# A change to a kernel

A Trainium2 kernel in raw Bass. Each change is traced through the code before it is run; then its result is given, and at the end why.

## The inputs

From the reference program:

~~~python
D_MODEL = 1024
BATCH = 1
SEQ = 1024
DEPTH = 1
N_MIXERS = 3
NORM_EPS = 1e-6
L2_EPS = 1e-6
BRANCH = 2 * D_MODEL
GDN_DK = 128
GDN_HEADS = D_MODEL // GDN_DK
GDN_DV = BRANCH // GDN_HEADS
GDN_QK = GDN_HEADS * GDN_DK
GDN_V = GDN_HEADS * GDN_DV
GDN_CONV = 4
GDN_CHUNK = 64
GDN_SPLITS = (GDN_QK, GDN_QK, GDN_V, GDN_V, GDN_HEADS, GDN_HEADS)
GDN_IN = sum(GDN_SPLITS)
HGRN_DK = 128
HGRN_HEADS = D_MODEL // HGRN_DK
HGRN_DV = BRANCH // HGRN_HEADS
HGRN_F = HGRN_HEADS * HGRN_DK
HGRN_V = HGRN_HEADS * HGRN_DV
HGRN_CHUNK = 16
HGRN_SPLITS = (HGRN_F, HGRN_F, HGRN_V, HGRN_V)
HGRN_IN = sum(HGRN_SPLITS)
RWKV_DH = 64
RWKV_HEADS = BRANCH // RWKV_DH
RWKV_DECAY_LORA = 64
RWKV_AAA_LORA = 64
RWKV_SPLITS = (BRANCH, BRANCH, BRANCH, BRANCH, RWKV_DECAY_LORA, RWKV_AAA_LORA)
RWKV_IN = sum(RWKV_SPLITS)
RWKV_GN_EPS = RWKV_DH * 1e-5
N_GDN = (DEPTH + N_MIXERS - 1) // N_MIXERS
N_HGRN = (DEPTH + N_MIXERS - 2) // N_MIXERS
N_RWKV = DEPTH // N_MIXERS
def setup_inputs(seed: int = 0) -> dict:
    key = jax.random.key(seed)
    ks = iter(jax.random.split(key, 32))
    nrm = lambda shape, s: jax.random.normal(next(ks), shape, jnp.float32) * s
    uni = lambda shape, lo, hi: jax.random.uniform(next(ks), shape, jnp.float32, lo, hi)
    D = D_MODEL
    dt = jnp.exp(uni((N_GDN, GDN_HEADS), float(np.log(1e-3)), float(np.log(1e-1))))
    return {
        "x": nrm((BATCH, SEQ, D), 1.0),
        "c": nrm((BATCH, D), 1.0),
        "ada_w": nrm((DEPTH, D, 3 * D), 0.5 * D ** -0.5),
        "ada_b": nrm((DEPTH, 3 * D), 0.1),
        "norm_w": 1.0 + nrm((DEPTH, D), 0.02),
        "gdn_w_in": nrm((N_GDN, D, GDN_IN), D ** -0.5),
        "gdn_conv_w": nrm((N_GDN, GDN_CONV, 2 * GDN_QK + GDN_V), GDN_CONV ** -0.5),
        "gdn_a_log": jnp.log(uni((N_GDN, GDN_HEADS), 1.0, 16.0)),
        "gdn_dt_bias": dt + jnp.log(-jnp.expm1(-dt)),
        "gdn_norm_w": 1.0 + nrm((N_GDN, GDN_DV), 0.02),
        "gdn_w_out": nrm((N_GDN, GDN_V, D), GDN_V ** -0.5),
        "hgrn_w_in": nrm((N_HGRN, D, HGRN_IN), D ** -0.5),
        "hgrn_lb_logits": nrm((DEPTH, HGRN_F), 0.1),
        "hgrn_norm_w": 1.0 + nrm((N_HGRN, HGRN_DV), 0.02),
        "hgrn_w_out": nrm((N_HGRN, HGRN_V, D), HGRN_V ** -0.5),
        "rwkv_w_in": nrm((N_RWKV, D, RWKV_IN), D ** -0.5),
        "rwkv_mu": uni((N_RWKV, RWKV_IN), 0.0, 1.0),
        "rwkv_w0": uni((N_RWKV, BRANCH), -6.0, -1.0),
        "rwkv_w_lora_up": nrm((N_RWKV, RWKV_DECAY_LORA, BRANCH), 0.5 * RWKV_DECAY_LORA ** -0.5),
        "rwkv_a0": nrm((N_RWKV, BRANCH), 0.1),
        "rwkv_a_lora_up": nrm((N_RWKV, RWKV_AAA_LORA, BRANCH), 0.5 * RWKV_AAA_LORA ** -0.5),
        "rwkv_k_k": 0.85 + nrm((N_RWKV, BRANCH), 0.02),
        "rwkv_k_a": 1.0 + nrm((N_RWKV, BRANCH), 0.02),
        "rwkv_r_k": nrm((N_RWKV, RWKV_HEADS, RWKV_DH), 0.1),
        "rwkv_ln_w": 1.0 + nrm((N_RWKV, BRANCH), 0.02),
        "rwkv_ln_b": nrm((N_RWKV, BRANCH), 0.02),
        "rwkv_w_out": nrm((N_RWKV, BRANCH, D), BRANCH ** -0.5),
        "final_norm_w": 1.0 + nrm((D,), 0.02),
    }
def setup_inputs(seed=0):
    import zlib
    import numpy as np
    out = dict(_drawn_inputs(seed))
    spreads = {}
    factors = {'norm_w': 8.0, 'gdn_norm_w': 8.0, 'final_norm_w': 3.112}
    for name, (base, spread) in spreads.items():
        noise = np.random.default_rng([zlib.crc32(name.encode()), seed]).standard_normal(out[name].shape)
        drawn = base * np.exp(spread * noise) if base else spread * noise
        out[name] = __import__('jax').numpy.asarray(drawn.astype(out[name].dtype))
    for name, factor in factors.items():
        out[name] = (out[name] * factor).astype(out[name].dtype)
    return out
~~~

## The kernel

This version passes the check below. Parts that the changes do not touch are left out, as marked.

~~~python
from contextlib import ExitStack
import concourse.bass as bass
from concourse import mybir
F32 = mybir.dt.float32
F32R = mybir.dt.float32r
ALU = mybir.AluOpType
ACT = mybir.ActivationFunctionType
P = 128
D_MODEL = 1024
SEQ = 1024
HEADS = 8
DK = 128
DV = 256
NORM_EPS = 1e-6
L2_EPS = 1e-6
KT = D_MODEL // P
UNITS = 2 * HEADS
HALF = SEQ // 2
NCH = HALF // P
TILES = SEQ // P
TAPS = 4
PIECES = 6
CONVED = 4
WTILES = 8
MM = 3 * KT
Z_OFF = 2 * HEADS * DK + HEADS * DV
V_OFF = 2 * HEADS * DK
BA_OFF = Z_OFF + HEADS * DV
BLK = 16
NBLK = P // BLK
def build(nc, x, c, ada_w, ada_b, norm_w, w_in, conv_w, a_log, dt_bias, gdn_norm_w, w_out,
          final_norm_w, out):
    ctx = ExitStack()
    with ctx:
        def sb(name, shape, dt=F32):
            return ctx.enter_context(nc.sbuf_tensor(name, shape, dt))
        def sem(name):
            return ctx.enter_context(nc.semaphore(name))
# ... lines 39 to 54 left out
        after = sb("after", [P, P])
# ... lines 56 to 79 left out
        small = sb("small", [P, 64])
        blk_id = sb("blk_id", [NBLK * NCH, BLK, BLK])
        state = sb("state", [P, DV])
        def part(at, n, **dims):
            v = work[:, at:at + n]
            return v.rearrange(dims.pop("to"), **dims) if dims else v
        fin = part(0, 2048, to="p (s d) -> p s d", s=2)
        cv = part(0, 2048, to="p (m t) -> p m t", m=4)
# ... lines 88 to 99 left out
        tm = part(11264, 512, to="p (c t) -> p c t", c=NCH)
        blk_n, blk_y, blk_tmp = (work[0:NBLK * NCH, o:o + BLK * BLK].rearrange("p (i j) -> p i j", i=BLK)
                                 for o in (9728, 9984, 3072))
        r_rhs = part(10240, 256)
# ... lines 104 to 108 left out
        junk = part(11776, 256)
        t_comp = part(3328, NCH * BLK, to="p (c t) -> p c t", c=NCH)
        junk_b = part(3392, P)
        ada_buf = part(0, 4096, to="p (s n) -> p s n", s=2)
# ... lines 113 to 124 left out
        bank = [ctx.enter_context(nc.psum_tensor(f"bank{i}", [P, 512], F32)) for i in range(8)]
        PER = dict(
# ... lines 127 to 140 left out
        S = {name: sem(name) for name in PER}
        MAKERS = dict(
# ... lines 143 to 177 left out
                                                    sem("fin_step"))
        def at(name, u, n):
            return PER[name] * (u + 1) + n
        def prime(eng, which):
            for name in MAKERS[which].split():
                eng.sem_inc(S[name], PER[name])
        def passed(eng, name, u, n):
            eng.wait_ge(S[name], at(name, u, n))
        def tile_landed(eng, u, k):
            eng.wait_ge(raw_in[k % 2], 16 * (4 * u + k // 2 + 1))
        x_v = x.rearrange("b (t p) d -> p (b t) d", p=P)
        out_v = out.rearrange("b (t p) d -> p (b t) d", p=P)
        ada_v = ada_w.rearrange("o (p k) n -> p (o k) n", k=KT)
        w_in_v = w_in.rearrange("o (k p) n -> p (o k) n", p=P)
        w_out_v = w_out.rearrange("o (h k p) n -> p (o h) k n", k=2, p=P)
        w_raw_k = w_raw[:, :, :].rearrange("p s (k n) -> p s k n", k=KT)
        h_hi_v = h_hi[:, :, :].rearrange("p k (s t) -> p k s t", s=2)
        h_lo_v = h_lo[:, :, :].rearrange("p k (s t) -> p k s t", s=2)
        y_v = y[:, :, :].rearrange("p (s c) d -> p s c d", s=2)
        blk_gap = BLK * (P + 1)
        n_dram = nc.dram_tensor("n_dram", (NCH * NBLK * blk_gap,), F32).ap()
        n_rows = bass.AP(n_dram.tensor, 0, [[P, P], [NBLK * blk_gap, NCH], [1, P]])
        n_blocks = bass.AP(n_dram.tensor, 0, [[blk_gap, NBLK * NCH], [P, BLK], [1, BLK]])
        t_dram = nc.dram_tensor("t_dram", (NBLK * NCH, BLK, BLK), F32).ap()
        t_rows = bass.AP(t_dram.tensor, 0, [[BLK, P], [P * BLK, NCH], [1, BLK]])
        def pairs(m, lv):
            return m.rearrange("p c (b q w) -> p c b q w", q=2, w=BLK << lv)
        def halves(b, lv, at=0):
            return b[:, at:at + NCH * 64].rearrange("p (c b w) -> p c b w", c=NCH, w=BLK << lv)
        FILL_A = ((6, 6, 4), (6, 6, 4), (4, 2, 2), (2, 2, 4))
        FILL_TAIL = (14, 10)
        START_A = 20
        START_B = START_A + sum(sum(f) for f in FILL_A) + sum(FILL_TAIL)
        FILL_MERGE = 6
        START_MERGE = PIECES * MM - 5 * FILL_MERGE
        START_T = START_MERGE - 4
        block = ctx.enter_context(nc.Block())
        @block.sync
        def _(sp):
            def load_tile(u, k, wait=None):
                slot = k % 2
                if wait is not None:
                    wait()
                head = u // 2
                if k < PIECES:
                    off = ((HEADS + head) * DK, head * DK, V_OFF + head * DV, V_OFF + P + head * DV,
                           Z_OFF + head * DV, Z_OFF + P + head * DV)[k]
                    src, dst = w_in_v[:, :, bass.ds(off, P)], w_raw_k[:, slot, :, :]
                else:
                    src, dst = w_out_v[:, head, k - PIECES, :], w_raw[:, slot, :]
                sp.dma_start(dst, src).then_inc(raw_in[slot], 16)
            def next_tile(u, k):
                if k < 2:
                    load_tile(u, k, lambda: sp.wait_ge(S["wo_lo_done"], 2 * u + k + 1))
                else:
                    load_tile(u, k, lambda: passed(sp, "w_lo_done", u, k - 1))
            def invert_out(u):
                passed(sp, "n_done", u, 1)
                sp.dma_start(n_rows, nmat).then_inc(n_stored, 16)
                sp.wait_ge(n_stored, 16 * (u + 1))
                passed(sp, "decay_mm", u, 1)
                sp.dma_start(blk_n[:, :, :], n_blocks).then_inc(blk_in, 16)
            def invert_back(u):
                passed(sp, "base_step", u, 2 * BLK - 1)
                sp.dma_start(t_dram, blk_y[:, :, :]).then_inc(t_stored, 16)
                sp.wait_ge(t_stored, 16 * (u + 1))
                sp.dma_start(t_comp, t_rows).then_inc(t_back, 16)
# ... lines 245 to 276 left out
            def phase_b(u, last=False):
                next_tile(u, 6)
                invert_back(u)
                next_tile(u, 7)
                if not last:
                    for k in range(4):
                        next_tile(u + 1, k)
# ... lines 284 to 298 left out
        def _(pe):
            prime(pe, "tensor")
            def project(u, first, last):
                for n in range(first, last):
                    m, r = divmod(n, MM)
                    k, part_no = divmod(r, 3)
                    if r == 0:
                        passed(pe, "w_lo_done", u, m + 1)
                        passed(pe, "evacuated", u, m - 1)
                    w, h = ((w_hi, h_hi_v), (w_hi, h_lo_v), (w_lo, h_hi_v))[part_no]
                    mm = nc.tensor.matmul(bank[m % 2][:, :], w[:, m % 2, k, :], h[:, k, u % 2, :],
                                          start=(r == 0), stop=(r == MM - 1))
                    if r == MM - 1:
                        mm.then_inc(S["projected"], 1)
            def turn_o(g, c):
                passed(pe, "o_scaled", g, c + 1)
                passed(pe, "qs_scaled", g, min(c + 2, 4))
                for m in range(2):
                    mm = nc.tensor.transpose(bank[3][:, m * P:(m + 1) * P], o_n[:, m * P:(m + 1) * P], ident[:, :])
                mm.then_inc(S["o_turned"], 1)
            def out_project(g, c, u, n):
                if c == 0 and n == 0:
                    passed(pe, "wo_lo_done", g, 2)
                    if u is not None:
                        passed(pe, "decay_exp", u, 1)
                if n == 0:
                    passed(pe, "og_lo_done", g, c + 1)
                    passed(pe, "y_added", g, c)
                for m in range(2):
                    for q, (a, w) in enumerate(((og_hi, wo_hi), (og_hi, wo_lo), (og_lo, wo_hi))):
                        mm = nc.tensor.matmul(bank[6 + n][:, :], a[:, m, :], w[:, m, n * 512:(n + 1) * 512],
                                              start=(m == 0 and q == 0), stop=(m == 1 and q == 2))
                if n == 1:
                    mm.then_inc(S["out_done"], 1)
            def decay_exponents(u):
                passed(pe, "g_after_done", u, 1)
                passed(pe, "attn_out", u, 0)
                nc.tensor.matmul(bank[7][:, :], upto[:, :], g_after.rearrange("p c t -> p (c t)"),
                                 start=True, stop=True).then_inc(S["decay_mm"], 1)
            def turn_k(u, which):
                passed(pe, "silu_done", u, 1)
                passed(pe, "merge_d_out" if which == 0 else "n_done", u, which)
                for c in range(NCH):
                    mm = nc.tensor.transpose(bank[5][:, c * P:(c + 1) * P], cv[:, 0, c * P:(c + 1) * P], ident[:, :])
                mm.then_inc(S["k_turned"], 1)
            def k_gram(u):
                passed(pe, "k_squared", u, 4)
                for c in range(NCH):
                    k_c = cv[:, 0, c * P:(c + 1) * P]
                    mm = nc.tensor.matmul(bank[5][:, c * P:(c + 1) * P], k_c, k_c, start=True, stop=True)
                mm.then_inc(S["kk_done"], 1)
            def phase_a(u, g):
                pos = [START_A]
                def fill(n):
                    if u is not None:
                        project(u, pos[0], pos[0] + n)
                        pos[0] += n
                for c in range(NCH):
                    passed(pe, "state_done", g, c + 1)
                    if c == 0:
                        passed(pe, "kq_done", g, 1)
                        passed(pe, "v_scaled", g, 4)
                    passed(pe, "o_done", g, c)
                    nc.tensor.matmul(bank[2][:, 0:DV], kq[:, 0, c * P:(c + 1) * P], state[:, :],
                                     start=True, stop=True).then_inc(S["ks_done"], 1)
                    passed(pe, "og_done", g, max(c - 1, 0))
                    nc.tensor.matmul(bank[3][:, 0:DV], kq[:, 1, c * P:(c + 1) * P], state[:, :],
                                     start=True, stop=True).then_inc(S["qs_done"], 1)
                    if c >= 2:
                        out_project(g, c - 2, u, 0)
                    fill(FILL_A[c][0])
                    if c == 0:
                        passed(pe, "merge_d_out", g, 3)
                    else:
                        passed(pe, "x_out", g, c)
                    passed(pe, "r_done", g, c + 1)
                    nc.tensor.matmul(bank[4][:, 0:DV], u_fin[:, c, :], r_rhs, start=True, stop=True
                                     ).then_inc(S["x_done"], 1)
                    if c == 2 and u is not None:
                        turn_k(u, 0)
                    if c >= 2:
                        out_project(g, c - 2, u, 1)
                    fill(FILL_A[c][1])
                    if c == 0 and u is not None:
                        decay_exponents(u)
                    passed(pe, "x_out", g, c + 1)
                    nc.tensor.matmul(bank[4][:, DV:2 * DV], kdec[:, c, :], xs, start=True, stop=True
                                     ).then_inc(S["kv_done"], 1)
                    if c == 0:
                        passed(pe, "attn_out", g, 1)
                    nc.tensor.matmul(bank[2][:, 0:DV], attn_t[:, c, :], xs, start=True, stop=True
                                     ).then_inc(S["av_done"], 1)
                    if c > 0:
                        turn_o(g, c - 1)
                    fill(FILL_A[c][2])
                    if c == 2 and u is not None:
                        k_gram(u)
                fill(FILL_TAIL[0])
                turn_o(g, NCH - 1)
                for n in range(2):
                    out_project(g, NCH - 2, u, n)
                fill(FILL_TAIL[1])
                for n in range(2):
                    out_project(g, NCH - 1, u, n)
            def phase_b(u, last=False):
                project(u, START_B, START_B + 6)
                passed(pe, "silu_done", u, 2)
                passed(pe, "x_out", u, 0)
                passed(pe, "state_done", u, 0)
                for c in range(NCH):
                    mm = nc.tensor.transpose(bank[4][:, c * P:(c + 1) * P], cv[:, 1, c * P:(c + 1) * P], ident[:, :])
                mm.then_inc(S["q_turned"], 1)
                turn_k(u, 1)
                passed(pe, "o_done", u, 0)
                for c in range(NCH):
                    mm = nc.tensor.matmul(bank[2][:, c * P:(c + 1) * P], cv[:, 1, c * P:(c + 1) * P],
                                          cv[:, 0, c * P:(c + 1) * P], start=True, stop=True)
                mm.then_inc(S["qk_done"], 1)
                project(u, START_B + 6, START_T)
                passed(pe, "t_done", u, 1)
                passed(pe, "q_squared", u, 4)
                for c in range(NCH):
                    mm = nc.tensor.transpose(bank[4][:, c * P:(c + 1) * P], tm[:, c, :], ident[:, :])
# ... lines 422 to 427 left out
                for lv in range(3):
# ... lines 429 to 443 left out
                    for c in range(NCH):
                        p_c = pairs(pm[:, lv, :, :], lv)[:, c, :, 1, :] if lv < 2 else pm_last[:, c, :]
                        out_c = halves(d_bank, lv, DV)[:, c, :, :] if lv < 2 else d_bank[:, DV + c * 64:DV + (c + 1) * 64]
                        mm = nc.tensor.matmul(out_c, tm[:, c, :], p_c, start=True, stop=True)
                    mm.then_inc(S["merge_d"], 1)
# ... lines 449 to 454 left out
                mm.then_inc(S["attn_turned"], 1)
                if not last:
                    project(u + 1, 0, START_A - 8)
                passed(pe, "silu_done", u, 4)
# ... lines 459 to 464 left out
                mm.then_inc(S["v_turned"], 1)
                if not last:
                    project(u + 1, START_A - 8, START_A)
            pe.wait_ge(rows_in, 64)
# ... lines 469 to 471 left out
            def turn_x(half, first, last):
                for k in range(first, last):
                    if half == 1 or k >= 4:
                        pe.wait_ge(h_done, 8 * half + k - 3)
                    for t in range(4):
                        mm = nc.tensor.transpose(bank[2 + k % 4][:, t * P:(t + 1) * P],
                                                 xn[:, t, k * P:(k + 1) * P], ident[:, :])
                    mm.then_inc(x_turned, 1)
# ... lines 480 to 495 left out
            for t in range(TILES):
                for k in range(KT):
                    for q, (h, w) in enumerate(((h_hi, wba_hi), (h_lo, wba_hi), (h_hi, wba_lo))):
                        mm = nc.tensor.matmul(bank[6][:, t * 16:(t + 1) * 16], h[:, k, t * P:(t + 1) * P],
                                              w[:, k, :], start=(k == 0 and q == 0), stop=(k == KT - 1 and q == 2))
            mm.then_inc(ba_mm, 1)
            project(0, 48, 72)
# ... lines 503 to 526 left out
        def _(act):
            prime(act, "scalar")
            def split_hi(u, k):
                if k < PIECES:
                    tile_landed(act, u, k)
                    passed(act, "projected", u, k - 1)
                    nc.scalar.activation(w_hi[:, k % 2, :, :], w_raw_k[:, k % 2, :, :], ACT.Copy
                                         ).then_inc(S["w_hi_done"], 1)
                else:
                    passed(act, "wo_gated", u, k - 5)
                    passed(act, "out_done", u, 0)
                    nc.scalar.activation(wo_hi[:, k - PIECES, :], w_raw[:, k % 2, :], ACT.Copy
                                         ).then_inc(S["wo_hi_done"], 1)
            def evacuate(u, m):
                passed(act, "projected", u, m + 1)
                if m < CONVED:
                    passed(act, "conv_done", u, m - 1)
                    nc.scalar.activation(pre[:, m % 2, 3:3 + HALF], bank[m % 2][:, :], ACT.Copy
                                         ).then_inc(S["evacuated"], 1)
                else:
                    passed(act, "silu_done", u, m - 1)
                    nc.scalar.activation(th[:, m % 2, :], bank[m % 2][:, :], ACT.Tanh, scale=0.5
# ... lines 549 to 552 left out
            def tanh(u, m):
                passed(act, "conv_done", u, m + 1)
                passed(act, "silu_done", u, m - 1)
                nc.scalar.activation(th[:, m % 2, :], cv[:, m, :], ACT.Tanh, scale=0.5
                                     ).then_inc(S["tanh_done"], 1)
            def og_high(g, c):
                passed(act, "og_done", g, c + 1)
                passed(act, "out_done", g, c)
                nc.scalar.activation(og_hi[:, :, :], og, ACT.Copy).then_inc(S["og_hi_done"], 1)
            def square_k(u):
                passed(act, "k_turned", u, 1)
                passed(act, "k_norm", u, 0)
                for c in range(NCH):
                    if c == 0:
                        passed(act, "q_squared", u, 0)
                    passed(act, "k_squared", u, c)
                    nc.scalar.activation(junk_b, bank[5][:, c * P:(c + 1) * P], ACT.Square,
                                         accum_out=st[:, c:c + 1]).then_inc(S["k_squared"], 1)
            def decay_exp(u):
                passed(act, "decay_mm", u, 1)
                passed(act, "attn_done", u, 0)
                nc.scalar.activation(decay.rearrange("p c t -> p (c t)"), bank[7][:, :], ACT.Exp
                                     ).then_inc(S["decay_exp"], 1)
            def phase_a(u, g):
                for c in range(NCH):
                    passed(act, "qs_done", g, c + 1)
                    passed(act, "o_done", g, c)
                    nc.scalar.activation(qss, bank[3][:, 0:DV], ACT.Identity, scale=e_gc[:, g, c:c + 1]
                                         ).then_inc(S["qs_scaled"], 1)
                    if u is not None and c == 0:
                        evacuate(u, 0)
                    passed(act, "x_done", g, c + 1)
                    passed(act, "av_done", g, c)
                    nc.scalar.activation(xs, bank[4][:, 0:DV], ACT.Copy).then_inc(S["x_out"], 1)
                    if u is not None:
                        if c == 0:
                            split_hi(u, 2)
                        elif c == 1:
                            tanh(u, 0)
                        elif c == 2:
                            square_k(u)
                    if c > 0:
                        og_high(g, c - 1)
                    passed(act, "o_done", g, c + 1)
                    passed(act, "o_mean", g, c)
                    passed(act, "o_squared", g, c)
                    nc.scalar.activation(junk, o_raw, ACT.Square, accum_out=oss[:, 0:1]
                                         ).then_inc(S["o_squared"], 1)
                    if u is not None:
                        if c == 0:
                            decay_exp(u)
                        elif c == 1:
                            evacuate(u, 1)
                            split_hi(u, 3)
                if u is not None:
                    tanh(u, 1)
                    evacuate(u, 2)
                og_high(g, NCH - 1)
                if u is not None:
                    split_hi(u, 4)
            def phase_b(u, last=False):
                passed(act, "q_turned", u, 1)
                passed(act, "q_norm", u, 0)
                for c in range(NCH):
                    if c == 0:
                        passed(act, "k_squared", u, 4)
                    passed(act, "q_squared", u, c)
                    nc.scalar.activation(junk_b, bank[4][:, c * P:(c + 1) * P], ACT.Square,
                                         accum_out=st[:, NCH + c:NCH + c + 1]).then_inc(S["q_squared"], 1)
                evacuate(u, 3)
                split_hi(u, 5)
                split_hi(u, 6)
                tanh(u, 2)
                passed(act, "t_turned", u, 1)
                nc.scalar.activation(u_fin.rearrange("p c t -> p (c t)"), bank[4][:, :], ACT.Copy
                                     ).then_inc(S["u_out"], 1)
                if not last:
                    split_hi(u + 1, 0)
                split_hi(u, 7)
                tanh(u, 3)
                evacuate(u, 4)
                evacuate(u, 5)
                if not last:
                    split_hi(u + 1, 1)
                passed(act, "attn_turned", u, 1)
                nc.scalar.activation(attn_t.rearrange("p c t -> p (c t)"), bank[7][:, :], ACT.Copy
                                     ).then_inc(S["attn_out"], 1)
                passed(act, "v_turned", u, 1)
                passed(act, "scalars_done", u, 1)
                for c in range(NCH):
                    nc.scalar.activation(vt[:, c, :], bank[2 + c // 2][:, (c % 2) * DV:(c % 2 + 1) * DV], ACT.Identity,
                                         scale=sc[:, 2, c:c + 1]).then_inc(S["v_scaled"], 1)
            act.wait_ge(c_in, 16)
            nc.scalar.activation(c_th[:, :], c_col[:, :], ACT.Tanh, scale=0.5).then_inc(c_step, 1)
            def square_x(half):
                act.wait_ge(x_in[half], 16)
                for t in range(4 * half, 4 * half + 4):
                    if t > 0:
                        act.wait_ge(x_squared, t)
                    nc.scalar.activation(hf.rearrange("p s t -> p (s t)"), y[:, t, :], ACT.Square,
                                         accum_out=xss[:, t:t + 1]).then_inc(x_squared, 1)
            def evacuate_h(half, first, last):
                for k in range(first, last):
                    n = 8 * half + k
                    act.wait_ge(x_turned, n + 1)
                    if n >= 2:
                        act.wait_ge(h_split, n - 1)
                    nc.scalar.activation(hf[:, k % 2, :], bank[2 + k % 4][:, :], ACT.Identity,
                                         bias=mod[:, k:k + 1], scale=mod[:, 8 + k:9 + k]).then_inc(h_done, 1)
# ... lines 662 to 701 left out
            for t in range(TILES):
                passed(act, "y_added", UNITS - 1, 4 if t >= 4 else 0)
                if t > 0:
                    act.wait_ge(fin_squared, t)
# ... lines 706 to 708 left out
        def _(dve):
            prime(dve, "vector")
            stt = nc.vector.scalar_tensor_tensor
            def convolve(u, m, taps=range(TAPS)):
                head = u // 2
                tile = (8 + head, head, 16 + 2 * head, 17 + 2 * head)[m]
                r = m % 2
                for j in taps:
                    tap = cw[:, bass.ds(tile + 32 * j, 1)]
                    if j == 0:
                        passed(dve, "evacuated", u, m + 1)
                        passed(dve, "qk_done" if m < 2 else "v_turned", u, 0)
                        if m == 0:
                            passed(dve, "kq_done", u, 0)
                        i = nc.vector.tensor_scalar(cv[:, m, :], pre[:, r, 0:HALF], tap, None, ALU.mult)
                    else:
                        passed(dve, "conv_step", u, 4 * m + j)
                        i = stt(out=cv[:, m, :], in0=pre[:, r, j:j + HALF], scalar=tap, in1=cv[:, m, :],
                                op0=ALU.mult, op1=ALU.add)
                    i.then_inc(S["conv_step"], 1)
                if taps[-1] == TAPS - 1:
                    nc.vector.tensor_scalar(tails[:, m, 0:3], pre[:, r, HALF:HALF + 3], even[:, bass.ds(u, 1)],
                                            None, ALU.mult)
                    passed(dve, "conv_step", u, 4 * m + 4)
                    nc.vector.tensor_copy(pre[:, r, 0:3], tails[:, (m + 2) % 4, 0:3]).then_inc(S["conv_done"], 1)
            def silu(u, m):
                passed(dve, "tanh_done", u, m + 1)
                if m < CONVED:
                    t = cv[:, m, :]
                else:
                    passed(dve, "evacuated", u, m + 1)
                    t = zt[:, m - 4, :]
                stt(out=t, in0=th[:, m % 2, :], scalar=1.0, in1=t, op0=ALU.add, op1=ALU.mult
                    ).then_inc(S["silu_done"], 1)
            def norm_o(g, c):
                passed(dve, "o_pow", g, c + 1)
                passed(dve, "o_turned", g, c)
                nc.vector.tensor_scalar(o_n, o_raw, oss[:, 2:3], sc[:, 4, c:c + 1], ALU.mult, ALU.mult
                                        ).then_inc(S["o_scaled"], 1)
            def gate_o(g, c):
                passed(dve, "o_turned", g, c + 1)
                passed(dve, "og_lo_done", g, c)
                if c == 0:
                    passed(dve, "silu_done", g, 6)
                for m in range(2):
                    i = stt(out=og[:, m, :], in0=bank[3][:, m * P:(m + 1) * P], scalar=small[:, 32 + m:33 + m],
                            in1=zt[:, m, c * P:(c + 1) * P], op0=ALU.mult, op1=ALU.mult)
                i.then_inc(S["og_done"], 1)
            def add_y(g, c):
                passed(dve, "out_done", g, c + 1)
                for n in range(2):
                    yt = y_v[:, g % 2, c, n * 512:(n + 1) * 512]
                    i = nc.vector.tensor_tensor(yt, bank[6 + n][:, :], yt, ALU.add)
                i.then_inc(S["y_added"], 1)
            def k_scalars(u):
                passed(dve, "k_norm", u, 1)
                nc.vector.tensor_tensor(sn[:, 0, :], beta[:, u, :], rs[:, 0:NCH], ALU.mult
                                        ).then_inc(S["k_scalar"], 1)
                passed(dve, "k_scalar", u, 1)
                nc.vector.tensor_tensor(sn[:, 1, :], sn[:, 0, :], rs[:, 0:NCH], ALU.mult
                                        ).then_inc(S["k_scalar"], 1)
            def make_n(u):
                passed(dve, "k_scalar", u, 2)
                passed(dve, "decay_done", u, 1)
                passed(dve, "kk_done", u, 1)
                for c in range(NCH):
                    i = stt(out=nmat[:, c, :], in0=bank[5][:, c * P:(c + 1) * P], scalar=sn[:, 1, c:c + 1],
                            in1=decay[:, c, :], op0=ALU.mult, op1=ALU.mult)
                i.then_inc(S["n_done"], 1)
            def decay_k(u):
                passed(dve, "kv_done", u, 0)
                passed(dve, "k_turned", u, 2)
                for c in range(NCH):
                    i = nc.vector.tensor_scalar(kdec[:, c, :], bank[5][:, c * P:(c + 1) * P], e_kd[:, u, c:c + 1],
                                                None, ALU.mult)
                i.then_inc(S["kdec_done"], 1)
            def invert_blocks(u, first, last):
                if first == 0:
                    dve.wait_ge(blk_in, 16 * (u + 1))
                    nc.vector.tensor_copy(blk_y[:, :, :], blk_id[:, :, :]).then_inc(S["base_step"], 1)
                for j in range(first, last):
                    shape = [NBLK * NCH, BLK - 1 - j, j + 1]
                    tmp, below = blk_tmp[:, j + 1:, 0:j + 1], blk_y[:, j + 1:, 0:j + 1]
                    passed(dve, "base_step", u, 2 * j + 1)
                    nc.vector.tensor_tensor(tmp, blk_n[:, j + 1:, j:j + 1].to_broadcast(shape),
                                            blk_y[:, j:j + 1, 0:j + 1].to_broadcast(shape), ALU.mult
                                            ).then_inc(S["base_step"], 1)
                    passed(dve, "base_step", u, 2 * j + 2)
                    nc.vector.tensor_tensor(below, below, tmp, ALU.subtract).then_inc(S["base_step"], 1)
            def phase_a(u, g):
                passed(dve, "qs_done", g, 0)
                nc.vector.tensor_scalar(state[:, :], state[:, :], odd[:, bass.ds(g, 1)], None, ALU.mult
                                        ).then_inc(S["state_done"], 1)
                for c in range(NCH):
                    passed(dve, "ks_done", g, c + 1)
                    passed(dve, "v_scaled", g, c + 1)
                    passed(dve, "x_done", g, c)
                    stt(out=r_rhs, in0=bank[2][:, 0:DV], scalar=sc[:, 1, c:c + 1], in1=vt[:, c, :],
                        op0=ALU.mult, op1=ALU.add).then_inc(S["r_done"], 1)
                    if c > 0:
                        norm_o(g, c - 1)
                    if u is not None:
                        if c == 0:
                            convolve(u, 0, range(0, 2))
                        elif c == 1:
                            silu(u, 0)
                        elif c == 2:
                            convolve(u, 1, range(0, 2))
                        else:
                            k_scalars(u)
                            make_n(u)
                            convolve(u, 1, range(2, 3))
                    passed(dve, "kv_done", g, c + 1)
                    passed(dve, "qs_done", g, c + 1)
                    stt(out=state[:, :], in0=state[:, :], scalar=e_gl[:, g, c:c + 1], in1=bank[4][:, DV:2 * DV],
                        op0=ALU.mult, op1=ALU.add).then_inc(S["state_done"], 1)
                    passed(dve, "av_done", g, c + 1)
                    passed(dve, "qs_scaled", g, c + 1)
                    passed(dve, "o_scaled", g, c)
                    nc.vector.tensor_tensor(o_raw, bank[2][:, 0:DV], qss, ALU.add).then_inc(S["o_done"], 1)
                    if u is not None and c == 0:
                        convolve(u, 0, range(2, 4))
                    if c > 0:
                        gate_o(g, c - 1)
                    if c == 2:
                        add_y(g, 0)
                    passed(dve, "o_squared", g, c + 1)
                    nc.vector.tensor_scalar(oss[:, 1:2], oss[:, 0:1], sc[:, 5, c:c + 1], NORM_EPS,
                                            ALU.mult, ALU.add).then_inc(S["o_mean"], 1)
                    if u is not None and c == 3:
                        convolve(u, 1, range(3, 4))
                norm_o(g, 3)
                add_y(g, 1)
                gate_o(g, 3)
                if u is not None:
                    silu(u, 1)
                    invert_blocks(u, 0, BLK // 2)
                add_y(g, 2)
                if u is not None:
                    invert_blocks(u, BLK // 2, BLK - 1)
                add_y(g, 3)
            def phase_b(u, last=False):
                convolve(u, 2)
                dve.wait_ge(t_back, 16 * (u + 1))
                passed(dve, "out_done", u, 0)
                nc.vector.tensor_tensor(tm.rearrange("p c (b w) -> p c b w", w=BLK),
                                        t_comp.unsqueeze(2).to_broadcast([P, NCH, NBLK, BLK]),
                                        diag_mask[:, :].rearrange("p (b w) -> p b w", w=BLK).unsqueeze(1)
                                        .to_broadcast([P, NCH, NBLK, BLK]), ALU.mult).then_inc(S["t_done"], 1)
                decay_k(u)
                passed(dve, "qk_done", u, 1)
                passed(dve, "av_done", u, 0)
                nc.vector.tensor_tensor(attn, bank[2][:, :].rearrange("p (c t) -> p c t", c=NCH), decay, ALU.mult
                                        ).then_inc(S["attn_done"], 1)
                silu(u, 2)
                for lv in range(3):
                    w = BLK << lv
                    nb = 64 // w
                    passed(dve, "merge_p", u, lv + 1)
                    p_out = (pairs(pm[:, lv, :, :], lv)[:, :, :, 1, :] if lv < 2
                             else pm_last.rearrange("p c (b w) -> p c b w", w=w))
                    mask = pair_mask[:, lv, :].rearrange("p (b q w) -> p b q w", q=2, w=w)[:, :, 1, :]
                    nc.vector.tensor_tensor(p_out, halves(bank[5], lv, (lv % 2) * DV),
                                            mask.unsqueeze(1).to_broadcast([P, NCH, nb, w]), ALU.mult
                                            ).then_inc(S["merge_p_out"], 1)
                    if lv < 2:
                        convolve(u, 3, range(2 * lv, 2 * lv + 1))
                    passed(dve, "merge_d", u, lv + 1)
                    d_bank = bank[(6, 4, 6)[lv]]
                    if lv < 2:
                        t_even = pairs(tm, lv)[:, :, :, 0, :]
                        nc.vector.tensor_tensor(t_even, t_even, halves(d_bank, lv), ALU.subtract)
                    u_odd = pairs(u_fin, lv)[:, :, :, 1, :]
                    nc.vector.tensor_tensor(u_odd, u_odd, halves(d_bank, lv, DV), ALU.subtract
                                            ).then_inc(S["merge_d_out"], 1)
                    if lv < 2:
                        convolve(u, 3, range(2 * lv + 1, 2 * lv + 2))
                passed(dve, "q_norm", u, 1)
                passed(dve, "o_mean", u, 0)
                passed(dve, "o_scaled", u, 0)
                nc.vector.tensor_scalar(sc[:, 4, :], rs[:, NCH:2 * NCH], DK ** -0.5, None, ALU.mult
                                        ).then_inc(S["scalar_step"], 1)
                nc.vector.tensor_scalar(sc[:, 2, :], sn[:, 0, :], 0.5, None, ALU.mult)
                stt(out=sc[:, 1, :], in0=sn[:, 1, :], scalar=-1.0, in1=e_gc[:, u, :], op0=ALU.mult, op1=ALU.mult)
                passed(dve, "scalar_step", u, 1)
                stt(out=sc[:, 5, :], in0=sc[:, 4, :], scalar=1.0 / DV, in1=sc[:, 4, :], op0=ALU.mult, op1=ALU.mult
                    ).then_inc(S["scalars_done"], 1)
                silu(u, 3)
                passed(dve, "qs_done", u, 0)
                nc.vector.tensor_copy(kq, cv[:, 0:2, :]).then_inc(S["kq_done"], 1)
                silu(u, 4)
                silu(u, 5)
            def norm_x(half):
                dve.wait_ge(x_pow, half + 1)
                if half == 1:
                    dve.wait_ge(x_turned, KT)
                for t in range(4):
                    nc.vector.tensor_scalar(xn[:, t, :], y[:, 4 * half + t, :],
                                            xrs[:, 4 * half + t:4 * half + t + 1], None, ALU.mult
                                            ).then_inc(xn_done, 1)
            def sum_ada(k, lo, hi, base):
                dve.wait_ge(ada_in[k % 2], 16 * (base // 2 + k // 2 + 1))
                src = (ada_buf if lo == 0 else gate_buf)[:, k % 2, :]
                if k == 0:
                    i = nc.vector.tensor_scalar(ada_acc[:, lo:hi], src, c_th[:, 0:1], None, ALU.mult)
                else:
                    dve.wait_ge(ada_summed, base + k)
                    i = stt(out=ada_acc[:, lo:hi], in0=src, scalar=c_th[:, k:k + 1], in1=ada_acc[:, lo:hi],
                            op0=ALU.mult, op1=ALU.add)
                i.then_inc(ada_summed, 1)
            def split_h(half, first, last):
                for k in range(first, last):
                    n = 8 * half + k
                    dve.wait_ge(h_done, n + 1)
                    nc.vector.tensor_copy(h_hi_v[:, k, half, :], hf[:, k % 2, :]).then_inc(hi_step, 1)
                    dve.wait_ge(hi_step, n + 1)
                    nc.vector.tensor_tensor(h_lo_v[:, k, half, :], hf[:, k % 2, :],
                                            h_hi_v[:, k, half, :].bitcast(F32), ALU.subtract
                                            ).then_inc(h_split, 1)
# ... lines 928 to 949 left out
            split_h(1, 0, KT)
            silu(0, 0)
            dve.wait_ge(wba_split, 1)
            nc.vector.tensor_tensor(wba_lo, wba_raw, wba_hi.bitcast(F32), ALU.subtract
                                    ).then_inc(wba_split, 1)
            convolve(0, 1)
            silu(0, 1)
            dve.wait_ge(beta_step, 1)
            nc.vector.tensor_scalar(beta[:, :, :], beta[:, :, :], 1.0, None, ALU.add).then_inc(beta_step, 1)
# ... lines 959 to 982 left out
            make_n(0)
            invert_blocks(0, 0, BLK - 1)
            with dve.Fori(0, UNITS - 1) as u:
                phase_b(u)
# ... lines 987 to 997 left out
        def _(pool):
            prime(pool, "gpsimd")
            step = [0]
            def then(i):
                step[0] += 1
                i.then_inc(const_step, 1)
                pool.wait_ge(const_step, step[0])
            def select(ap, pattern, base, channel, op, fill):
                then(nc.gpsimd.affine_select(out=ap, in_=ap, compare_op=op, fill=fill, base=base, pattern=pattern,
                                             channel_multiplier=channel))
# ... lines 1008 to 1016 left out
            select(lower[:, :], [[-1, P]], 0, 1, ALU.is_ge, 0.0)
            select(blk_id[:, :, :], [[1, BLK], [-1, BLK]], 0, 0, ALU.not_equal, 1.0)
            for lv in range(3):
                s = BLK << lv
                n = P // (2 * s)
                m = pair_mask[:, lv, :].rearrange("p (b q w) -> p b q w", q=2, w=s)[:, :, 1, :]
# ... lines 1023 to 1025 left out
            then(nc.gpsimd.memset(diag_mask[:, :], 1.0))
            d_blocks = diag_mask[:, :].rearrange("p (b w) -> p b w", w=BLK)
            select(d_blocks, [[-BLK, NBLK], [0, BLK]], 0, 1, ALU.is_ge, 0.0)
            select(d_blocks, [[BLK, NBLK], [0, BLK]], BLK - 1, -1, ALU.is_ge, 0.0)
            nc.gpsimd.memset(even[:, 0:UNITS:2], 1.0)
            nc.gpsimd.memset(odd[:, 1:UNITS:2], 1.0)
# ... lines 1032 to 1036 left out
            def row_power(half):
                xs_ = xss[:, 4 * half:4 * half + 4]
                pool.wait_ge(x_squared, 4 * half + 4)
                nc.gpsimd.tensor_scalar(xs_, xs_, 1.0 / D_MODEL, NORM_EPS, ALU.mult, ALU.add).then_inc(x_mean, 1)
                pool.wait_ge(x_mean, half + 1)
                nc.gpsimd.tensor_tensor(xrs[:, 4 * half:4 * half + 4], xs_, neg_half[:, 0:4], ALU.pow
                                        ).then_inc(x_pow, 1)
            def split_lo(u, k):
                if k < PIECES:
                    passed(pool, "w_hi_done", u, k + 1)
                    nc.gpsimd.tensor_tensor(w_lo[:, k % 2, :, :], w_raw_k[:, k % 2, :, :],
                                            w_hi[:, k % 2, :, :].bitcast(F32), ALU.subtract
                                            ).then_inc(S["w_lo_done"], 1)
                else:
                    passed(pool, "wo_hi_done", u, k - 5)
                    nc.gpsimd.tensor_tensor(wo_lo[:, k - PIECES, :], w_raw[:, k % 2, :],
                                            wo_hi[:, k - PIECES, :].bitcast(F32), ALU.subtract
                                            ).then_inc(S["wo_lo_done"], 1)
            def gate_tile(u, k):
                tile_landed(pool, u, k)
                nc.gpsimd.tensor_tensor(w_raw[:, k % 2, :], w_raw[:, k % 2, :], gate_bc[:, :], ALU.mult
                                        ).then_inc(S["wo_gated"], 1)
            def mask_g(u):
                pool.wait_ge(t_back, 16 * u)
                nc.gpsimd.tensor_tensor(g_after, after[:, :].unsqueeze(1).to_broadcast([P, NCH, P]),
                                        g_tab[:, u, :].unsqueeze(2).to_broadcast([P, NCH, P]), ALU.mult
                                        ).then_inc(S["g_after_done"], 1)
            def mask_decay(u):
                passed(pool, "decay_exp", u, 1)
                nc.gpsimd.tensor_tensor(decay, decay, lower[:, :].unsqueeze(1).to_broadcast([P, NCH, P]), ALU.mult
                                        ).then_inc(S["decay_done"], 1)
            def norm(u, which, cols):
                passed(pool, f"{which}_squared", u, 4)
                nc.gpsimd.tensor_tensor(rs[:, cols], st[:, cols], l2_eps4[:, 0:NCH], ALU.add
                                        ).then_inc(S[f"{which}_norm_step"], 1)
                passed(pool, f"{which}_norm_step", u, 1)
                nc.gpsimd.tensor_tensor(rs[:, cols], rs[:, cols], neg_half[:, 0:NCH], ALU.pow
                                        ).then_inc(S[f"{which}_norm"], 1)
            def og_low(g, c):
                passed(pool, "og_hi_done", g, c + 1)
                nc.gpsimd.tensor_tensor(og_lo[:, :, :], og, og_hi[:, :, :].bitcast(F32), ALU.subtract
                                        ).then_inc(S["og_lo_done"], 1)
            def phase_a(u, g):
                for c in range(NCH):
                    if u is not None:
                        if c == 0:
                            split_lo(u, 2)
                        elif c == 2:
                            passed(pool, "scalars_done", u, 0)
                            norm(u, "k", slice(0, NCH))
                    if c > 0:
                        og_low(g, c - 1)
                    passed(pool, "o_mean", g, c + 1)
                    nc.gpsimd.tensor_tensor(oss[:, 2:3], oss[:, 1:2], neg_half[:, 0:1], ALU.pow
                                            ).then_inc(S["o_pow"], 1)
                    if u is not None and c == 1:
                        mask_decay(u)
                        split_lo(u, 3)
                og_low(g, 3)
                if u is not None:
                    split_lo(u, 4)
            def phase_b(u, last=False):
                norm(u, "q", slice(NCH, 2 * NCH))
                gate_tile(u, 6)
                split_lo(u, 5)
                split_lo(u, 6)
                gate_tile(u, 7)
                if not last:
                    split_lo(u + 1, 0)
                split_lo(u, 7)
                if not last:
                    split_lo(u + 1, 1)
                    mask_g(u + 1)
            row_power(0)
            split_lo(0, 0)
            split_lo(0, 1)
            row_power(1)
            split_lo(0, 2)
            split_lo(0, 3)
            pool.wait_ge(g_step, 4)
            mask_g(0)
            mask_decay(0)
            norm(0, "k", slice(0, NCH))
            split_lo(0, 4)
            with pool.Fori(0, UNITS - 1) as u:
                phase_b(u)
                phase_a(u + 1, u)
            phase_b(UNITS - 1, last=True)
            phase_a(None, UNITS - 1)
            for t in range(TILES):
                pool.wait_ge(fin_squared, t + 1)
                nc.gpsimd.tensor_scalar(fss[:, t:t + 1], fss[:, t:t + 1], 1.0 / D_MODEL, NORM_EPS, ALU.mult, ALU.add
                                        ).then_inc(fin_step, 1)
                pool.wait_ge(fin_step, t + 1)
                nc.gpsimd.tensor_tensor(frs[:, t:t + 1], fss[:, t:t + 1], neg_half[:, 0:1], ALU.pow
                                        ).then_inc(fin_pow, 1)
_INS = ["x", "c", "ada_w", "ada_b", "norm_w", "gdn_w_in", "gdn_conv_w", "gdn_a_log", "gdn_dt_bias",
        "gdn_norm_w", "gdn_w_out", "final_norm_w"]
def kernel(**inputs):
# ... lines 1136 to 1140 left out
    for name in _INS:
        a = np.ascontiguousarray(inputs[name])
        arrays[f"in_{name}"] = a
        args.append(nc.dram_tensor(f"in_{name}", a.shape, mybir.dt.from_np(a.dtype), kind="ExternalInput").ap())
    args.append(nc.dram_tensor("out_0", (1, SEQ, D_MODEL), F32, kind="ExternalOutput").ap())
# ... lines 1146 to 1149 left out
~~~

## The check

Each version is built for the chip and then run in the instruction-level simulator with its race detector on. The run must end, and the outputs must be finite and agree with the reference within bounds. A version can fail by a data race, a semaphore race, a deadlock, NaN or inf, wrong values, a read of memory that it has not written, or a refusal by the build. The simulator fills memory that was never written with NaN and refuses most reads of bytes that still belong to an earlier tile.

## Change 1, to the kernel above

~~~diff
--- before.py
+++ after.py
@@ -204,8 +204,8 @@
             return m.rearrange("p c (b q w) -> p c b q w", q=2, w=BLK << lv)
         def halves(b, lv, at=0):
             return b[:, at:at + NCH * 64].rearrange("p (c b w) -> p c b w", c=NCH, w=BLK << lv)
-        FILL_A = ((6, 6, 4), (6, 6, 4), (4, 2, 2), (2, 2, 4))
-        FILL_TAIL = (14, 10)
+        FILL_A = ((6, 6, 4), (6, 6, 4), (0, 4, 4), (2, 2, 4))
+        FILL_TAIL = (8, 10)
         START_A = 20
         START_B = START_A + sum(sum(f) for f in FILL_A) + sum(FILL_TAIL)
         FILL_MERGE = 6
@@ -381,6 +381,8 @@
                     fill(FILL_A[c][1])
                     if c == 0 and u is not None:
                         decay_exponents(u)
+                    if c > 0:
+                        turn_o(g, c - 1)
                     passed(pe, "x_out", g, c + 1)
                     nc.tensor.matmul(bank[4][:, DV:2 * DV], kdec[:, c, :], xs, start=True, stop=True
                                      ).then_inc(S["kv_done"], 1)
@@ -388,8 +390,6 @@
                         passed(pe, "attn_out", g, 1)
                     nc.tensor.matmul(bank[2][:, 0:DV], attn_t[:, c, :], xs, start=True, stop=True
                                      ).then_inc(S["av_done"], 1)
-                    if c > 0:
-                        turn_o(g, c - 1)
                     fill(FILL_A[c][2])
                     if c == 2 and u is not None:
                         k_gram(u)
@@ -584,6 +584,8 @@
                     passed(act, "x_done", g, c + 1)
                     passed(act, "av_done", g, c)
                     nc.scalar.activation(xs, bank[4][:, 0:DV], ACT.Copy).then_inc(S["x_out"], 1)
+                    if c > 0:
+                        og_high(g, c - 1)
                     if u is not None:
                         if c == 0:
                             split_hi(u, 2)
@@ -591,8 +593,6 @@
                             tanh(u, 0)
                         elif c == 2:
                             square_k(u)
-                    if c > 0:
-                        og_high(g, c - 1)
                     passed(act, "o_done", g, c + 1)
                     passed(act, "o_mean", g, c)
                     passed(act, "o_squared", g, c)
@@ -810,14 +810,16 @@
                     if u is not None:
                         if c == 0:
                             convolve(u, 0, range(0, 2))
-                        elif c == 1:
-                            silu(u, 0)
                         elif c == 2:
                             convolve(u, 1, range(0, 2))
                         else:
                             k_scalars(u)
                             make_n(u)
                             convolve(u, 1, range(2, 3))
+                    if c > 0:
+                        gate_o(g, c - 1)
+                    if u is not None and c == 1:
+                        silu(u, 0)
                     passed(dve, "kv_done", g, c + 1)
                     passed(dve, "qs_done", g, c + 1)
                     stt(out=state[:, :], in0=state[:, :], scalar=e_gl[:, g, c:c + 1], in1=bank[4][:, DV:2 * DV],
@@ -828,8 +830,6 @@
                     nc.vector.tensor_tensor(o_raw, bank[2][:, 0:DV], qss, ALU.add).then_inc(S["o_done"], 1)
                     if u is not None and c == 0:
                         convolve(u, 0, range(2, 4))
-                    if c > 0:
-                        gate_o(g, c - 1)
                     if c == 2:
                         add_y(g, 0)
                     passed(dve, "o_squared", g, c + 1)
@@ -842,10 +842,10 @@
                 gate_o(g, 3)
                 if u is not None:
                     silu(u, 1)
-                    invert_blocks(u, 0, BLK // 2)
+                    invert_blocks(u, 0, 5)
                 add_y(g, 2)
                 if u is not None:
-                    invert_blocks(u, BLK // 2, BLK - 1)
+                    invert_blocks(u, 5, BLK - 1)
                 add_y(g, 3)
             def phase_b(u, last=False):
                 convolve(u, 2)
@@ -1081,11 +1081,11 @@
                     if u is not None:
                         if c == 0:
                             split_lo(u, 2)
-                        elif c == 2:
-                            passed(pool, "scalars_done", u, 0)
-                            norm(u, "k", slice(0, NCH))
                     if c > 0:
                         og_low(g, c - 1)
+                    if u is not None and c == 2:
+                        passed(pool, "scalars_done", u, 0)
+                        norm(u, "k", slice(0, NCH))
                     passed(pool, "o_mean", g, c + 1)
                     nc.gpsimd.tensor_tensor(oss[:, 2:3], oss[:, 1:2], neg_half[:, 0:1], ALU.pow
                                             ).then_inc(S["o_pow"], 1)
@@ -1096,10 +1096,10 @@
                 if u is not None:
                     split_lo(u, 4)
             def phase_b(u, last=False):
-                norm(u, "q", slice(NCH, 2 * NCH))
                 gate_tile(u, 6)
                 split_lo(u, 5)
                 split_lo(u, 6)
+                norm(u, "q", slice(NCH, 2 * NCH))
                 gate_tile(u, 7)
                 if not last:
                     split_lo(u + 1, 0)
~~~

### Trace

1. The hunks, in order.
   - `FILL_A[2]` becomes `(0, 4, 4)` and `FILL_TAIL` becomes `(8, 10)`. This touches `START_B` and the projection counts into `bank[0]` and `bank[1]`.
   - PE: `turn_o(g, c - 1)` moves ahead of the `x_out` wait. It touches `bank[3]`, `o_n` and `o_turned`.
   - Scalar queue: `og_high(g, c - 1)` moves ahead of `split_hi`/`tanh`/`square_k`. It touches `og`, `og_hi` and `og_hi_done`.
   - Vector queue: the branch `elif c == 1: silu(u, 0)` is removed, `gate_o(g, c - 1)` moves ahead of the state update, and `silu(u, 0)` follows it under its own `if`. It touches `og`, `bank[3]`, `cv`, `og_done` and `silu_done`.
   - Vector queue: the `invert_blocks` split moves from 8 to 5. It touches `blk_y`, `blk_tmp` and `base_step`.
   - Pool: `norm(u, "k", ...)` moves after `og_low`, and `norm(u, "q", ...)` moves after `split_lo(u, 6)`. It touches `st`, `rs`, `k_norm` and `q_norm`.

2. Fill counts. `MM` is 24. The sums of `FILL_A` are 16 + 16 + 8 + 8 = 48 both before and after. The tail drops from 24 to 18, so `START_B` drops from 92 to 86.
   - In `phase_a`, c=0 runs n = 20..35, c=1 runs 36..51, c=2 runs 52..59, c=3 runs 60..67, and the tail runs 68..75 and 76..85.
   - `phase_b` runs 86..91, then 92..109, since `START_T` = 144 - 30 - 4 = 110. No index is skipped or repeated in the loop.
   - `fill(0)` gives an empty range. The prologue call after `project(0, 48, 72)` is left out, so nothing is claimed about it.

3. Does moving the end of piece 3 (n=95) past `qk_done` block anything? `evacuate(u, 3)` waits for `projected` 4, but it follows the q squares, which need only `q_turned`. PE reaches n=95 after `qk_done`, and n=96 needs `w_lo_done` 5 and `evacuated` 3, both produced in `phase_a`. That order has no cycle.

4. PE `turn_o` at c=1. It needs `o_scaled` 1 from `norm_o(g, 0)`, which the vector queue issues right after `r_done` 2, and `qs_scaled` 2 from the first scalar operation of c=1. Both precede anything that needs `o_turned` 1. `bank[3]` is overwritten only after `qss` has been read, by that same `qs_scaled` wait. The next write, at c=2, is held by `passed(pe, "og_done", g, max(c - 1, 0))`, which is `og_done` 1. The bank is ordered.

5. Scalar `og_high(g, 0)` at c=1 waits for `og_done` 1, so it depends on the vector queue reaching `gate_o(g, 0)`. `x_out` 2 is already issued by then. Whether the vector queue gets there depends on the next step.

6. The vector branch after the edit reads `if c == 0: convolve(u, 0, range(0, 2))`, `elif c == 2: convolve(u, 1, range(0, 2))`, `else: k_scalars(u)`, `make_n(u)`, `convolve(u, 1, range(2, 3))`. Which trips take the `else`? Formerly c=1 had its own branch, so only c=3 did. Now c=1 and c=3 both do. The new `if u is not None and c == 1: silu(u, 0)` comes later and does not take c=1 out of the chain.

7. First trip with u=1, g=0, at c=1. The vector queue issues `r_done` 2 and `norm_o(0, 0)`, then `k_scalars(1)`, whose first line is `passed(dve, "k_norm", u, 1)`. That asks for unit 1's k norm.
   - The increment comes only from `norm(u, "k", ...)`, which Pool issues in `phase_a` at c == 2. The prologue's `norm(0, "k", ...)` serves unit 0.
   - The prime adds `PER["k_norm"]` once, which is the offset that `at` accounts for with `PER[name] * (u + 1)`. Can unit 0's increment meet the wait? With one norm per unit, the count is `PER` plus 1 after unit 0, against 2 * `PER` + 1 wanted, so no.

8. Can Pool get there while the vector queue waits?
   - Pool at c=1 first runs `og_low(0, 0)`, waiting for `og_hi_done` 1. That needs `og_high(0, 0)`, which needs `og_done` 1, which needs `gate_o(0, 0)`. On the vector queue that stands after the blocked `k_scalars(1)`.
   - Independently, `norm` waits for `k_squared` 4, from `square_k(1)`, which waits for `k_turned` 1. PE issues `turn_k(1, 0)` at c=2, after `passed(pe, "state_done", g, c + 1)` with value 3. The state update of c=1 that raises it stands behind the same blocked wait. `turn_k` also needs `silu_done(1, 1)`, from `silu(1, 0)`, again behind it.
   - Every route to unit 1's `k_norm` passes through a later vector instruction. The Trainium skill's PSUM page states that the vector queue is strict FIFO, so nothing behind the wait overtakes it.

9. Could another fault show first? Up to c=0 of this trip the vector order is unchanged. At c=1 the out-of-place `make_n` and `convolve(u, 1, range(2, 3))` would read unready data, but they stand behind the blocked wait and never start. PE goes on through `turn_o(0, 0)`, `kv_done` 2 and its fills, then stops on `state_done` 3. The scalar queue stops on `og_done` 1, and Pool on `og_hi_done` 1.

10. Remaining hunks, briefly.
   - `invert_blocks(u, 5, BLK - 1)` starts with a wait for `base_step` 11, and j = 0..4 leaves 1 + 10 = 11. The steps join exactly.
   - In `phase_b`, `split_lo(u, 5)` and `split_lo(u, 6)` need `split_hi` 5 and 6, whose printed waits (`projected`, `wo_gated`, `out_done(u, 0)`) do not include `q_norm`. The vector queue asks for `q_norm` only after its merges. No cycle comes from that move.
   - The k norm keeps its `scalars_done` wait.

11. Forecast. The moved transpose and gate are ordered by `o_scaled`, `qs_scaled` and `og_done`. The deciding fault is the `else` that now catches c=1: `k_scalars(1)` waits for a `k_norm` whose producers all wait for later vector work. It occurs on every schedule, in the first `phase_a` with a next unit, so the run is expected to stop there with four engines waiting.

Verdict before the run: it deadlocks (chance of passing: 2 in 100).

### Result

The version deadlocked.

~~~text
DeadlockException: Deadlock detected!
simulate(): machine quiescent with 6 timeline(s) still parked — deadlock:
  Core 0: DVE waits for PL, PL waits for ACT, ACT waits for DVE.
  The program has branches, so an instruction said to be still to come may never run.
  Core 0: DVE is stuck at I-3480 (FusedRegOps, just before kernel.py:765): k_norm (Sem119) is 2 and must be >= 3. PL I-3317 (TensorTensor, kernel.py:1073) would add 1, but comes 10 instructions after I-3294, where PL is stuck.
  Core 0: PL is stuck at I-3294 (TensorTensor, kernel.py:1077): og_hi_done (Sem160) is 4 and must be >= 5. ACT I-1816 (Activation, kernel.py:561) would add 1, but comes 1 instruction after I-1815, where ACT is stuck; 7 more instructions would add to it.
  Core 0: ACT is stuck at I-1815 (EventSemaphore, just before kernel.py:561): og_done (Sem159) is 4 and must be >= 5. DVE I-2631 (TensorScalarPtr, kernel.py:754) would add 1, but comes 15 instructions after I-3480, where DVE is stuck; 7 more instructions would add to it.
  Core 0: SP is stuck at I-3423 (FusedRegOps, just before kernel.py:228): w_lo_done (Sem101) is 15 and must be >= 16. PL I-3244 (TensorTensor, kernel.py:1047) adds 1 on each pass of its loop, and PL is stuck in that loop at I-3294; 6 more instructions would add to it.
  Core 0: PE is stuck at I-1102 (EventSemaphore, just before kernel.py:362): state_done (Sem152) is 7 and must be >= 8. DVE I-2510 (TensorScalarPtr, kernel.py:800) adds 1 on each pass of its loop, and DVE is stuck in that loop at I-3480; 9 more instructions would add to it.
~~~

## Trying a fix

Steps 6 to 8 found it: the `else` now catches c == 1. DVE is stuck on `k_norm`, 2 of 3, PL on `og_hi_done`, 4 of 5, and ACT on `og_done`, 4 of 5. The repair must confine `k_scalars`, `make_n` and the third tap to c == 3.

~~~diff
--- before.py
+++ after.py
@@ -813,5 +813,5 @@
                         elif c == 2:
                             convolve(u, 1, range(0, 2))
-                        else:
+                        elif c == 3:
                             k_scalars(u)
                             make_n(u)
~~~

At c == 1 the vector queue goes from `norm_o` straight to `gate_o`, which releases `og_high`, `og_low` and later the k norm. At c == 2 `gate_o(g, 1)` needs only `o_turned` and `og_lo_done`, both reachable, and `k_scalars` then runs once per unit. The early gate and the late q norm remain new orders, and buffers in left-out lines may share their bytes. The printed waits cover both moves, so a pass is likely. Chance of passing: 88 in 100.

The patched version passed the check.

The patched version passed the check, which bears out the forecast. It was not run on a chip. The patch cures the fault: c=1 reaches no `k_scalars`, and no wait is added. It gives up nothing of the change; the early `turn_o` and `gate_o`, the new fill counts and the later norms all stay. They passed together, and no run tested any of those hunks alone.

## Why change 1 failed

A wait blocks everything later on the same in-order queue; the PSUM page of the Trainium skill gives VectorE's queue as strict FIFO. Before the change, `elif c == 1: silu(u, 0)` kept c=1 out of the `else`, so `k_scalars(u)` ran only at c=3, after Pool's k norm of c=2. A chip would hang too: the hang-debugging page lists unsatisfiable semaphore waits as a cause of hangs (not run).

The trace in hindsight. The forecast was right. Steps 6 to 8 decided it, and they hold.

Step 11 is false in "four engines waiting": the message names five stuck queues, SP among them, with `w_lo_done` at 15 and 16 required.

Step 9 is false in saying that `make_n` and `convolve(u, 1, range(2, 3))` "would read unready data" at c=1: their own printed waits, among them `kk_done` and `conv_step` 6, would hold them. Step 4 is loose in "after `qss` has been read": `qs_scaled` marks the read of `bank[3]` into `qss`. Step 3's "need only `q_turned`" leaves out the printed waits on `q_norm` and `k_squared`, which earlier work raises. Step 10's list of waits leaves out `tile_landed`, and the q squares that stand ahead of `split_hi` on the scalar queue; those ask only for the previous unit's `q_norm`, so its conclusion stands.

Step 7's count rested on left-out `PER` lines; "`PER` plus 1" against "2 * `PER` + 1" with `PER` 1 gives 2 and 3, as printed. The stops that step 9 forecast for PE, Pool and the scalar queue are confirmed.

To carry over. When a branch is lifted out of an `if`/`elif`/`else` chain inside an unrolled loop, run every trip value through what remains, since a trip may now fall into the `else` and wait on work that later instructions of its own queue must enable.
